# A change to a kernel

A Trainium2 kernel in Tile. Each change is traced through the code before it is run; then its result is given, and at the end why.

## The inputs

From the reference program:

~~~python
D_MODEL = 1024
BATCH = 1
SEQ = 512
DEPTH = 1
RET_HEADS = 4
RET_DK = 64
RET_DV = 128
RET_QK = RET_HEADS * RET_DK
RET_V = RET_HEADS * RET_DV
CHUNK = 128
FOX_HEADS = 8
FOX_DH = 64
FOX_W = FOX_HEADS * FOX_DH
Q_BLOCK = 128
D_FF = -(-8 * D_MODEL // (3 * 256)) * 256
ROPE_BASE = 10000.0
EPS = 1e-6
IN_SIZES = (RET_QK, RET_QK, RET_V, RET_V, FOX_W, FOX_W, FOX_W, FOX_HEADS, D_MODEL, D_MODEL)
IN_COLS = sum(IN_SIZES)
kernel_name = "hybrid_retention_fox_gated_block"
_drawn_inputs = setup_inputs
def setup_inputs(seed: int = 0) -> dict:
    key = jax.random.key(seed)
    ks = jax.random.split(key, 16)
    f32 = jnp.float32
    nrm = lambda k, shp: jax.random.normal(k, shp, f32)
    L = DEPTH
    return {
        "x": nrm(ks[0], (BATCH, SEQ, D_MODEL)),
        "g_mix": 1.0 + 0.02 * nrm(ks[1], (L, D_MODEL)),
        "w_in": nrm(ks[2], (L, D_MODEL, IN_COLS)) * D_MODEL ** -0.5,
        "b_forget": 1.0 + 0.5 * nrm(ks[3], (L, FOX_HEADS)),
        "g_ret_norm": 1.0 + 0.02 * nrm(ks[4], (L, RET_V)),
        "w_ret_o": nrm(ks[5], (L, RET_V, D_MODEL)) * RET_V ** -0.5,
        "g_fox_q": 1.0 + 0.02 * nrm(ks[6], (L, FOX_DH)),
        "g_fox_k": 1.0 + 0.02 * nrm(ks[7], (L, FOX_DH)),
        "w_fox_o": nrm(ks[8], (L, FOX_W, D_MODEL)) * FOX_W ** -0.5,
        "w_out": nrm(ks[9], (L, D_MODEL, D_MODEL)) * D_MODEL ** -0.5,
        "g_ffn": 1.0 + 0.02 * nrm(ks[10], (L, D_MODEL)),
        "w_gate": nrm(ks[11], (L, D_MODEL, D_FF)) * D_MODEL ** -0.5,
        "w_up": nrm(ks[12], (L, D_MODEL, D_FF)) * D_MODEL ** -0.5,
        "w_down": nrm(ks[13], (L, D_FF, D_MODEL)) * D_FF ** -0.5,
    }
def setup_inputs(seed=0):
    import zlib
    import numpy as np
    out = dict(_drawn_inputs(seed))
    spreads = {}
    factors = {'g_mix': 3.226, 'g_ret_norm': 8.0, 'g_fox_q': 8.0, 'g_fox_k': 8.0, 'g_ffn': 11.645}
    for name, (base, spread) in spreads.items():
        noise = np.random.default_rng([zlib.crc32(name.encode()), seed]).standard_normal(out[name].shape)
        drawn = base * np.exp(spread * noise) if base else spread * noise
        out[name] = __import__('jax').numpy.asarray(drawn.astype(out[name].dtype))
    for name, factor in factors.items():
        out[name] = (out[name] * factor).astype(out[name].dtype)
    return out
~~~

## The kernel

This version passes the check below.

~~~python
import math
from contextlib import ExitStack
import numpy as np
import concourse.bass as bass
import concourse.tile as tile
from concourse import mybir
from concourse._compat import with_exitstack
F32 = mybir.dt.float32
F32R = mybir.dt.float32r
I32 = mybir.dt.int32
BF16 = mybir.dt.bfloat16
AF = mybir.ActivationFunctionType
ALU = mybir.AluOpType
AX = mybir.AxisListType
P = 128
D = 1024
S = 512
NT = S // P
NK = D // P
RH, RDK, RDV = 4, 64, 128
FH, FD = 8, 64
CB = (0, 128, 384, 768, 1280)
DFF = 2816
NF = DFF // P
EPS = 1e-6
WARM = 9
NEG = -1e30
C_GMIX = 0
C_GFFN = C_GMIX + NK
C_BF = C_GFFN + NK
C_GQ = C_BF + FH
C_GK = C_GQ + 1
C_ZETA = C_GK + 1
C_GCH = C_ZETA + RH
C_EARLY = C_GCH + 2
T_ID = 0
T_TRI = T_ID + P
T_MASK = T_TRI + P
C_TAB = T_MASK + P
C_COS = 0
C_SIN = C_COS + NT * 2 * 32
C_DEC = C_SIN + NT * 2 * 32
C_GRET = C_DEC + RH * P
C_XI = C_GRET + RH * RDV
C_LATE = C_XI + 2 * P
@with_exitstack
def block_kernel(ctx: ExitStack, tc, x, xT, c_early, c_tab, c_late, w_qf, w_tok, w_a, w_y, w_o, w_gu, w_dn, out):
    nc = tc.nc
    PS = bass.MemoryType.PSUM
    tt, ts, stt = nc.vector.tensor_tensor, nc.vector.tensor_scalar, nc.vector.scalar_tensor_tensor
    act, mm = nc.scalar.activation, nc.tensor.matmul
    def f32(ap):
        return ap.bitcast(F32)
    cst = tc.alloc_tile_pool(name="cst", bufs=1, side="left")
    wp = tc.alloc_tile_pool(name="wp", bufs=1, side="left")
    hp = tc.alloc_tile_pool(name="hp", bufs=1, side="left")
    ftok = tc.alloc_tile_pool(name="ftok", bufs=1, side="left")
    rtok = tc.alloc_tile_pool(name="rtok", bufs=1, side="left")
    drp = tc.alloc_tile_pool(name="drp", bufs=1, space=bass.MemoryType.DRAM)
    rwk = tc.alloc_tile_pool(name="rwk", bufs=2, side="left")
    sm = ctx.enter_context(tc.tile_pool(name="sm", bufs=2, side="right"))
    orp = tc.alloc_tile_pool(name="orp", bufs=1, side="right")
    ps = tc.alloc_tile_pool(name="ps", bufs=2, space=PS)
    def bank(tag):
        return ps.tile([P, 512], F32, name=tag, tag=tag, bufs=2)
    ce = cst.tile([P, C_EARLY], F32, name="ce")
    warm = cst.tile([P, 512], BF16, name="warm")
    nc.vector.memset(warm, 0.0)
    nc.scalar.copy(out=warm[:, 0:1], in_=warm[:, 1:2])
    nc.sync.dma_start(out=ce, in_=c_early)
    ctab = cst.tile([P, C_TAB], F32, name="ctab")
    ident, tri, mask = (ctab[:, o:o + P] for o in (T_ID, T_TRI, T_MASK))
    def rsqrt(dst, ss, inv_n, shape, nm, pool=None):
        v = (pool or sm).tile(shape, F32, name=nm + "v", tag=nm + "v", bufs=1 if pool else 2)
        yi = (pool or sm).tile(shape, I32, name=nm + "y", tag=nm + "y", bufs=1 if pool else 2)
        a = (pool or sm).tile(shape, F32, name=nm + "a", tag=nm + "a", bufs=1 if pool else 2)
        y = yi.bitcast(F32)
        ts(out=v, in0=ss, scalar1=inv_n, scalar2=EPS, op0=ALU.mult, op1=ALU.add)
        ts(out=yi, in0=v.bitcast(I32), scalar1=1, scalar2=None, op0=ALU.logical_shift_right)
        ts(out=yi, in0=yi, scalar1=-1.0, scalar2=float(0x5F3759DF), op0=ALU.mult, op1=ALU.add)
        for i in range(3):
            stt(out=a, in0=y, scalar=-0.5, in1=y, op0=ALU.mult, op1=ALU.mult)
            tt(out=a, in0=a, in1=v, op=ALU.mult)
            stt(out=dst if i == 2 else y, in0=a, scalar=1.5, in1=y, op0=ALU.add, op1=ALU.mult)
    for _ in range(WARM):
        mm(bank("tp"), lhsT=warm[:, 0:P], rhs=warm, start=True, stop=True)
    WU = 1040
    RAW, WB = 2, 5
    def load_w(src, width=1024):
        raw = wp.tile([P, WU], F32, name="raw", tag="raw", bufs=RAW)
        nc.sync.dma_start(out=raw[:, :width], in_=src)
        return raw
    def split_raw(raw, width=1024, gain=None):
        h = wp.tile([P, WU], F32R, name="wh", tag="wh", bufs=WB)
        l = wp.tile([P, WU], F32R, name="wl", tag="wl", bufs=WB)
        if gain is None:
            nc.scalar.copy(out=h[:, :width], in_=raw[:, :width])
            tt(out=l[:, :width], in0=raw[:, :width], in1=f32(h)[:, :width], op=ALU.subtract)
        else:
            w = width // len(gain)
            for i, g in enumerate(gain):
                sl = slice(i * w, (i + 1) * w)
                act(out=h[:, sl], in_=raw[:, sl], func=AF.Copy, scale=g)
                stt(out=l[:, sl], in0=raw[:, sl], scalar=g, in1=f32(h)[:, sl], op0=ALU.mult, op1=ALU.subtract)
        return h, l
    def split_w(src, width=1024, gain=None):
        return split_raw(load_w(src, width), width, gain)
    def gmix(k):
        return ce[:, C_GMIX + k:C_GMIX + k + 1]
    def gffn(k):
        return ce[:, C_GFFN + k:C_GFFN + k + 1]
    def three(o, sh, sl, mh, ml, first, last):
        mm(o, lhsT=sh, rhs=mh, start=first, stop=False)
        mm(o, lhsT=sh, rhs=ml, start=False, stop=False)
        mm(o, lhsT=sl, rhs=mh, start=False, stop=last)
    def split_ps(src, h, l):
        nc.scalar.copy(out=h, in_=src)
        tt(out=l, in0=src, in1=f32(h), op=ALU.subtract)
    xh = hp.tile([P, NK, S], F32R, name="xh")
    xl = hp.tile([P, NK, S], F32R, name="xl")
    ss1 = cst.tile([P, NT], F32, name="ss1")
    rstd1 = cst.tile([P, NT], F32, name="rstd1")
    xf = [rtok.tile([P, 4, S], F32, name="xf", tag=f"rtok{i}") for i in range(2)]
    xs = [ftok.tile([P, 2, D], F32, name="xs", tag=n) for n in ("qf", "kf")]
    raws = [wp.tile([P, WU], F32, name="raw", tag="raw", bufs=RAW) for u in range(2)]
    spare = ftok.tile([P, 2, 1024], F32, name="spare", tag="vf")
    raws += [spare[:, u, :] for u in range(2)]
    first_units = [[wp.tile([P, WU], F32R, name=n, tag=n, bufs=WB) for n in ("wh", "wl")] for u in range(4)]
    for k in range(NK):
        u, cs = k // 2, slice(k % 2 * 512, k % 2 * 512 + 512)
        raw, xk, (h, l) = raws[u][:, cs], xf[k // 4][:, k % 4, :], first_units[u]
        nc.sync.dma_start(out=raw, in_=w_tok[2, u, :, cs])
        nc.sync.dma_start(out=xk, in_=xT[:, k, :])
        act(out=h[:, cs], in_=raw, func=AF.Copy, scale=gmix(k))
        nc.vector.tensor_copy(out=xh[:, k, :], in_=xk)
        stt(out=l[:, cs], in0=raw, scalar=gmix(k), in1=f32(h)[:, cs], op0=ALU.mult, op1=ALU.subtract)
        tt(out=xl[:, k, :], in0=xk, in1=f32(xh)[:, k, :], op=ALU.subtract)
    accs = [bank(("sc", "av")[t // 2]) for t in range(NT)]
    for k in range(NK):
        h, l = first_units[k // 2]
        cs = slice(k % 2 * 512, k % 2 * 512 + 512)
        for t in range(NT):
            tq = slice(t * P, (t + 1) * P)
            three(accs[t], xh[:, k, tq], xl[:, k, tq], h[:, cs], l[:, cs], k == 0, k == NK - 1)
    ahead = [load_w(w_tok[3, u]) for u in range(2)]
    for t2 in range(2):
        nc.sync.dma_start(out=xs[t2], in_=x[t2 * 256:(t2 + 1) * 256].rearrange("(t p) d -> p t d", p=P))
    for t in range(NT):
        junk = ftok.tile([P, D], BF16, name="junk", tag="sq", bufs=1)
        act(out=junk, in_=xs[t // 2][:, t % 2, :], func=AF.Square, accum_out=ss1[:, t:t + 1])
    rsqrt(rstd1, ss1, 1.0 / D, [P, NT], "n1")
    nc.sync.dma_start(out=ctab, in_=c_tab)
    cl = rtok.tile([P, C_LATE], F32, name="cl")
    nc.sync.dma_start(out=cl, in_=c_late)
    ones = cst.tile([P, P], F32, name="ones")
    nc.gpsimd.memset(ones, 1.0)
    gq = cst.tile([P, 1], F32, name="gq")
    nc.gpsimd.tensor_scalar_mul(gq, ce[:, C_GQ:C_GQ + 1], FD ** -0.5)
    gk = ce[:, C_GK:C_GK + 1]
    def broadcast_cols(r, dst):
        pb = bank("tp")
        for t in range(NT):
            rb = sm.tile([P, P], F32, name="rb", tag="rb")
            ts(out=rb, in0=ones, scalar1=r[:, t:t + 1], scalar2=None, op0=ALU.mult)
            nc.tensor.transpose(out=pb[:, t * P:(t + 1) * P], in_=rb, identity=ident)
        nc.scalar.copy(out=dst, in_=pb)
    def tok_group(src, evac, cuts=((0, 512),), ahead=()):
        width = 2 * cuts[-1][1]
        us = [split_raw(ahead[u] if u < len(ahead) else load_w(src[u], width), width, [gmix(2 * u), gmix(2 * u + 1)]) for u in range(4)]
        us = [(h[:, :width].rearrange("p (k c) -> p k c", k=2), l[:, :width].rearrange("p (k c) -> p k c", k=2)) for h, l in us]
        for t in range(NT):
            tq = slice(t * P, (t + 1) * P)
            accs = []
            for a, b in cuts:
                acc = bank("acc")
                for k in range(NK):
                    h, l = us[k // 2]
                    three(acc[:, :b - a], xh[:, k, tq], xl[:, k, tq], h[:, k % 2, a:b], l[:, k % 2, a:b], k == 0, k == NK - 1)
                accs.append(acc)
            evac(t, accs)
    def evac_to(dst, func):
        def f(t, accs):
            act(out=dst[:, t, :], in_=accs[0], func=func, scale=rstd1[:, t:t + 1])
        return f
    rz = rtok.tile([P, NT, 512], F32, name="rz", tag="rz")
    vr = rtok.tile([P, NT, 512], F32, name="vr", tag="rtok0")
    gs = rtok.tile([P, NT, 512], F32, name="gs", tag="rtok1")
    for t in range(NT):
        evac_to(rz, AF.Copy)(t, accs[t:])
    tok_group(w_tok[3], evac_to(vr, AF.Copy), ahead=ahead)
    tok_group(w_tok[4], evac_to(gs, AF.Silu))
    orh = orp.tile([P, RH, S], F32R, name="orh")
    orl = orp.tile([P, RH, S], F32R, name="orl")
    cosv = cl[:, C_COS:C_SIN].rearrange("p (t a o d) -> p t a o d", t=NT, a=2, o=1)
    sinv = cl[:, C_SIN:C_DEC].rearrange("p (t a o d) -> p t a o d", t=NT, a=2, o=1)
    dec = cl[:, C_DEC:C_GRET]
    gret = cl[:, C_GRET:C_XI]
    xiT = cl[:, C_XI:C_LATE].rearrange("p (a q) -> p a q", a=2)
    st = None
    for t in range(NT):
        gp = nc.gpsimd
        z5 = rz[:, t, :].rearrange("p (a h s d) -> p a h s d", a=2, h=RH, s=2)
        z1, z2 = z5[:, :, :, 0, :], z5[:, :, :, 1, :]
        c = cosv[:, t].broadcast_to([P, 2, RH, 32])
        s = sinv[:, t].broadcast_to([P, 2, RH, 32])
        rot = rwk.tile([P, 512], F32, name="rot", tag="rot")
        r5 = rot.rearrange("p (a h s d) -> p a h s d", a=2, h=RH, s=2)
        ta = rwk.tile([P, 2, RH, 32], F32, name="ta", tag="ta", bufs=1)
        tb = rwk.tile([P, 2, RH, 32], F32, name="tb", tag="tb", bufs=1)
        gp.tensor_tensor(out=ta, in0=z1, in1=c, op=ALU.mult)
        gp.tensor_tensor(out=tb, in0=z2, in1=s, op=ALU.mult)
        gp.tensor_tensor(out=r5[:, :, :, 0, :], in0=ta, in1=tb, op=ALU.subtract)
        td = rwk.tile([P, 2, RH, 32], F32, name="td", tag="ta", bufs=1)
        tcc = rwk.tile([P, 2, RH, 32], F32, name="tcc", tag="tb", bufs=1)
        gp.tensor_tensor(out=tcc, in0=z1, in1=s, op=ALU.mult)
        gp.tensor_tensor(out=td, in0=z2, in1=c, op=ALU.mult)
        gp.tensor_tensor(out=r5[:, :, :, 1, :], in0=tcc, in1=td, op=ALU.add)
        kz = rwk.tile([P, 256], F32, name="kz", tag="kz")
        gp.tensor_tensor(out=kz.rearrange("p (h d) -> p h d", h=RH), in0=rot[:, 256:512].rearrange("p (h d) -> p h d", h=RH),
                         in1=ce[:, C_ZETA:C_ZETA + RH].rearrange("p (h o) -> p h o", o=1).broadcast_to([P, RH, RDK]), op=ALU.mult)
        gp.tensor_tensor(out=gs[:, t, :], in0=gs[:, t, :], in1=gret, op=ALU.mult)
        rT = rwk.tile([P, 6, P], F32, name="rT", tag="rT")
        pt = bank("tp")
        for j in range(4):
            nc.tensor.transpose(out=pt[:, j * P:(j + 1) * P], in_=rot[:, j * P:(j + 1) * P], identity=ident)
        nc.scalar.copy(out=rT[:, 0:4, :], in_=pt.rearrange("p (j q) -> p j q", j=4))
        tt(out=rT[:, 4:6, :], in0=rT[:, 0:2, :], in1=xiT, op=ALU.mult)
        sT = rwk.tile([P, 512], F32, name="sT", tag="sT")
        o = [None, None]
        for e in range(2):
            rows = slice(e * 64, (e + 1) * 64)
            sp = bank("sc")
            for a in range(2):
                mm(sp[:, a * P:(a + 1) * P], lhsT=rT[rows, 2 + a, :], rhs=rT[rows, a, :], start=True, stop=True)
            tt(out=sT[:, e * 256:(e + 1) * 256], in0=sp[:, 0:256], in1=dec[:, e * 256:(e + 1) * 256], op=ALU.mult)
            o[e] = bank("av")
            for a in range(2):
                h = 2 * a + e
                os = slice(a * P, (a + 1) * P)
                mm(o[e][:, os], lhsT=sT[:, (2 * e + a) * P:(2 * e + a + 1) * P], rhs=vr[:, t, h * P:(h + 1) * P], start=True, stop=t == 0)
                if t:
                    mm(o[e][:, os], lhsT=rT[rows, 4 + a, :], rhs=st[rows, a, :], start=False, stop=True)
        o = [o[h % 2][:, (h // 2) * P:(h // 2 + 1) * P] for h in range(RH)]
        if t < NT - 1:
            kv = bank("tp")
            for h in range(RH):
                rows = slice((h % 2) * 64, (h % 2 + 1) * 64)
                mm(kv[rows, (h // 2) * P:(h // 2 + 1) * P], lhsT=kz[:, h * RDK:(h + 1) * RDK], rhs=vr[:, t, h * P:(h + 1) * P], start=True, stop=True)
            sn = rwk.tile([P, 2, P], F32, name="sn", tag="sn")
            if t == 0:
                nc.vector.tensor_copy(out=sn, in_=kv[:, 0:256].rearrange("p (a e) -> p a e", a=2))
            else:
                for a in range(2):
                    stt(out=sn[:, a, :], in0=st[:, a, :], scalar=ce[:, C_GCH + a:C_GCH + a + 1], in1=kv[:, a * P:(a + 1) * P], op0=ALU.mult, op1=ALU.add)
            st = sn
        mv = sm.tile([P, RH, 2], F32, name="mv", tag="mv")
        bs = sm.tile([P, RH, 6], F32, name="bs", tag="bs")
        r4 = sm.tile([P, RH], F32, name="r4", tag="r4")
        for h in range(RH):
            nc.vector.bn_stats(out=bs[:, h, :], in_=o[h])
            nc.vector.bn_aggr(out=mv[:, h, :], in_=bs[:, h, :])
        rsqrt(r4, mv[:, :, 1], 1.0, [P, RH], "n4")
        og = rwk.tile([P, 512], F32, name="og", tag="og", bufs=1)
        for h in range(RH):
            hs = slice(h * P, (h + 1) * P)
            ts(out=og[:, hs], in0=o[h], scalar1=mv[:, h, 0:1], scalar2=r4[:, h:h + 1], op0=ALU.subtract, op1=ALU.mult)
        tt(out=og, in0=og, in1=gs[:, t, :], op=ALU.mult)
        pt = bank("tp")
        for h in range(RH):
            nc.tensor.transpose(out=pt[:, h * P:(h + 1) * P], in_=og[:, h * P:(h + 1) * P], identity=ident)
        tq = slice(t * P, (t + 1) * P)
        split_ps(pt.rearrange("p (h q) -> p h q", h=RH), orh[:, :, tq], orl[:, :, tq])
    vf = ftok.tile([P, NT, FH * FD], F32, name="vf", tag="vf")
    qf = ftok.tile([P, NT, FH * FD], F32, name="qf", tag="qf")
    kf = ftok.tile([P, NT, FH * FD], F32, name="kf", tag="kf")
    fz = ftok.tile([P, NT, FH], F32, name="fz")
    def norm_heads(z):
        sq = ftok.tile([P, 512], F32, name="sq", tag="sq", bufs=1)
        act(out=sq, in_=z, func=AF.Square)
        s8 = sm.tile([P, FH], F32, name="s8", tag="s8")
        r8 = sm.tile([P, FH], F32, name="r8", tag="r8")
        nc.vector.tensor_reduce(out=s8, in_=sq.rearrange("p (h d) -> p h d", h=FH), axis=AX.X, op=ALU.add)
        rsqrt(r8, s8, 1.0 / FD, [P, FH], "n8")
        z3 = z.rearrange("p (h d) -> p h d", h=FH)
        nc.gpsimd.tensor_tensor(out=z3, in0=z3, in1=r8.rearrange("p (h o) -> p h o", o=1).broadcast_to([P, FH, FD]), op=ALU.mult)
    def evac_qf(t, accs):
        a, b = accs
        sc = rstd1[:, t:t + 1]
        act(out=qf[:, t, 0:256], in_=a[:, 0:256], func=AF.Copy, scale=sc)
        act(out=qf[:, t, 256:512], in_=b[:, 0:256], func=AF.Copy, scale=sc)
        stt(out=fz[:, t, :], in0=b[:, 256:264], scalar=sc, in1=ce[:, C_BF:C_BF + FH], op0=ALU.mult, op1=ALU.add)
        norm_heads(qf[:, t, :])
    def evac_kf(t, accs):
        act(out=kf[:, t, :], in_=accs[0], func=AF.Copy, scale=rstd1[:, t:t + 1])
        norm_heads(kf[:, t, :])
    tok_group(w_qf, evac_qf, ((0, 256), (256, 520)))
    fzf = fz.rearrange("p t h -> p (t h)")
    fa = ftok.tile([P, NT * FH], F32, name="fa")
    lf = ftok.tile([P, NT, FH], F32, name="lf")
    lff = lf.rearrange("p t h -> p (t h)")
    stt(out=fa, in0=fzf, scalar=-1.0, in1=fzf, op0=ALU.mult, op1=ALU.max)
    act(out=fa, in_=fa, func=AF.Exp, scale=-1.0)
    act(out=fa, in_=fa, func=AF.Ln, bias=1.0)
    stt(out=lff, in0=fzf, scalar=0.0, in1=fa, op0=ALU.min, op1=ALU.subtract)
    cps = bank("tp")
    mm(cps[:, :NT * FH], lhsT=tri, rhs=lff, start=True, stop=False)
    for j in range(NT - 1):
        mm(cps[:, (j + 1) * FH:NT * FH], lhsT=ones, rhs=lf[:, j:j + 1, :].broadcast_to([P, NT - 1 - j, FH]), start=False, stop=j == NT - 2)
    cs = ftok.tile([P, NT, FH], F32, name="cs")
    nc.vector.tensor_copy(out=cs, in_=cps[:, 0:NT * FH].rearrange("p (t h) -> p t h", t=NT))
    pc = bank("tp")
    for t in range(NT):
        nc.tensor.transpose(out=pc[0:FH, t * P:(t + 1) * P], in_=cs[:, t, :], identity=ident)
    cT = ftok.tile([FH, S], F32, name="cT")
    nc.vector.tensor_scalar_mul(cT, pc[0:FH, :], -1.0)
    cd = drp.tile([FH, S], F32, name="cd")
    nc.sync.dma_start(out=cd, in_=cT)
    tok_group(w_tok[1], evac_kf)
    rwk.release()
    rtok.release()
    fwk = tc.alloc_tile_pool(name="fwk", bufs=2, side="left")
    ofp = tc.alloc_tile_pool(name="ofp", bufs=1, side="right")
    sgp = tc.alloc_tile_pool(name="sgp", bufs=1, side="right")
    r1 = sgp.tile([P, S], F32, name="r1")
    ofh = ofp.tile([P, 4, S], F32R, name="ofh")
    ofl = ofp.tile([P, 4, S], F32R, name="ofl")
    def fox_bias(h):
        cb = fwk.tile([P, CB[-1]], F32, name="cb", tag="cb", bufs=2)
        for i in range(NT):
            nc.sync.dma_start(out=cb[:, CB[i]:CB[i + 1]], in_=cd[h:h + 1, :(i + 1) * P].broadcast_to([P, (i + 1) * P]))
        for i in range(NT):
            d = slice(CB[i + 1] - P, CB[i + 1])
            nc.gpsimd.tensor_tensor(out=cb[:, d], in0=cb[:, d], in1=mask, op=ALU.add)
        return cb
    def fox_scores(a):
        tq = [fwk.tile([P, S], F32R, name="tq", tag=f"tq{e}", bufs=1) for e in range(2)]
        tk = [fwk.tile([P, S], F32R, name="tk", tag=f"tk{e}", bufs=1) for e in range(2)]
        kl = fwk.tile([P, S], F32R, name="kl", tag="kl", bufs=1)
        ra, rb = slice(0, FD), slice(FD, P)
        pk = bank("tp")
        for t in range(NT):
            nc.tensor.transpose(out=pk[:, t * P:(t + 1) * P], in_=kf[:, t, a * P:(a + 1) * P], identity=ident)
        pq = bank("tp")
        for t in range(NT):
            nc.tensor.transpose(out=pq[:, t * P:(t + 1) * P], in_=qf[:, t, a * P:(a + 1) * P], identity=ident)
        for e, (r, o) in enumerate(((ra, rb), (rb, ra))):
            act(out=tk[e][r], in_=pk[r], func=AF.Copy, scale=gk[r])
            act(out=tq[e][r], in_=pq[r], func=AF.Copy, scale=gq[r])
            act(out=tk[e][o], in_=pk[r], func=AF.Copy, scale=gk[r])
            stt(out=kl[r], in0=pk[r], scalar=gk[r], in1=f32(tk[e])[r], op0=ALU.mult, op1=ALU.subtract)
            stt(out=tq[e][o], in0=pq[r], scalar=gq[r], in1=f32(tq[e])[r], op0=ALU.mult, op1=ALU.subtract)
        pTs = []
        for e, r in enumerate((ra, rb)):
            cb = fox_bias(2 * a + e)
            pT = fwk.tile([P, 5 * 384], F32, name="pT", tag="pT", bufs=3)
            pTs.append(pT)
            for i in range(NT):
                n = (i + 1) * P
                m = max(n, 256)
                qs = slice(i * P, n)
                sc = bank("sc")
                mm(sc[:, :m], lhsT=tq[e][:, qs], rhs=tk[e][:, :m], start=True, stop=False)
                mm(sc[:, :m], lhsT=tq[e][r, qs], rhs=kl[r, :m], start=False, stop=True)
                pr = fwk.tile([P, S], F32, name="pr", tag="pr", bufs=3)
                nm = sm.tile([P, 1], F32, name="nm", tag="nm", bufs=4)
                rs = sm.tile([P, 1], F32, name="rs", tag="rs", bufs=4)
                ri = sm.tile([P, 1], F32, name="ri", tag="ri", bufs=4)
                nc.vector.tensor_tensor_reduce(out=pr[:, :n], in0=cb[:, CB[i]:CB[i + 1]], in1=sc[:, :n], scale=-1.0, scalar=3e38,
                                               op0=ALU.add, op1=ALU.min, accum_out=nm)
                act(out=pr[:, :n], in_=pr[:, :n], func=AF.Exp, scale=-1.0, bias=nm, accum_out=rs)
                nc.vector.reciprocal(out=ri, in_=rs)
                ts(out=pr[:, :n], in0=pr[:, :n], scalar1=ri, scalar2=None, op0=ALU.mult)
                pt = bank("tp")
                for j in range(i + 1):
                    nc.tensor.transpose(out=pt[:, j * P:(j + 1) * P], in_=pr[:, j * P:(j + 1) * P], identity=ident)
                dst = pT_block(pT, i)
                src = pt[:, :n].rearrange("p (j q) -> p j q", j=i + 1)
                if i == 3:
                    nc.vector.tensor_copy(out=dst, in_=src)
                else:
                    nc.scalar.copy(out=dst, in_=src)
        return pTs
    def pT_block(pT, i):
        return pT[:, i * P:i * P + (i + 1) * 384].rearrange("p (j c) -> p j c", c=384)[:, :, 0:P]
    def fox_values(a, pTs):
        av = bank("av")
        for j in range(NT):
            for e in range(2):
                mm(av[e * FD:(e + 1) * FD, j * P:], lhsT=vf[:, j, (2 * a + e) * FD:(2 * a + e + 1) * FD],
                   rhs=pTs[e][:, j * 512:j * 384 + 512], start=j == 0, stop=j == NT - 1)
        split_ps(av, ofh[:, a, :], ofl[:, a, :])
    pTs = fox_scores(0)
    tok_group(w_tok[0], evac_to(vf, AF.Copy))
    broadcast_cols(rstd1, r1)
    fox_values(0, pTs)
    for a in range(1, 4):
        fox_values(a, fox_scores(a))
    def feat(src_units, mh, ml, nk, m2, acc):
        kk = 0
        for h, l in src_units:
            hv, lv = (v[:, :1024].rearrange("p (k c) -> p k c", k=4) for v in (h, l))
            for k in range(4):
                fs = slice(m2 * P, (m2 + 1) * P)
                three(acc, hv[:, k, fs], lv[:, k, fs], mh[:, kk, :], ml[:, kk, :], kk == 0, kk == nk - 1)
                kk += 1
    sig = {}
    def gates(mp):
        for g in range(2):
            us = [split_w(w_a[g, mp, u], 1024, [gmix(4 * u + i) for i in range(4)]) for u in range(2)]
            for m2 in range(2):
                acc = bank("acc")
                feat(us, xh, xl, NK, m2, acc)
                sg = sgp.tile([P, S], F32, name="sg", tag="sg", bufs=5)
                tt(out=sg, in0=acc, in1=r1, op=ALU.mult)
                sig[g, 2 * mp + m2] = sg
    gates(0)
    fwk.release()
    ftok.release()
    mgp = tc.alloc_tile_pool(name="mgp", bufs=1, side="left")
    mgh = mgp.tile([P, NK, S], F32R, name="mgh")
    mgl = mgp.tile([P, NK, S], F32R, name="mgl")
    for mp in range(4):
        if mp > 0:
            gates(mp)
        ur = [split_w(w_y[0, mp])]
        uf = [split_w(w_y[1, mp])]
        for m2 in range(2):
            m = 2 * mp + m2
            ar = bank("sc")
            feat(ur, orh, orl, 4, m2, ar)
            af = bank("av")
            feat(uf, ofh, ofl, 4, m2, af)
            s0, s1 = sig[0, m], sig[1, m]
            act(out=s0, in_=s0, func=AF.Sigmoid)
            act(out=s1, in_=s1, func=AF.Sigmoid)
            tt(out=s0, in0=ar, in1=s0, op=ALU.mult)
            tt(out=s1, in0=af, in1=s1, op=ALU.mult)
            tt(out=s0, in0=s0, in1=s1, op=ALU.add)
            nc.scalar.copy(out=mgh[:, m, :], in_=s0)
            tt(out=mgl[:, m, :], in0=s0, in1=f32(mgh)[:, m, :], op=ALU.subtract)
    sgp.release()
    ofp.release()
    orp.release()
    xp = tc.alloc_tile_pool(name="xp", bufs=1, side="right")
    xgh = xp.tile([P, NK, S], F32R, name="xgh")
    xgl = xp.tile([P, NK, S], F32R, name="xgl")
    x1 = xp.tile([P, NK, S], F32, name="x1")
    r2 = xp.tile([P, S], F32, name="r2")
    sqs = xp.tile([P, S], F32, name="sqs")
    for mp in range(4):
        us = [split_w(w_o[mp, u]) for u in range(2)]
        for m2 in range(2):
            m = 2 * mp + m2
            acc = bank(("acc", "av")[m2])
            feat(us, mgh, mgl, NK, m2, acc)
            xn = x1[:, m, :]
            tt(out=xn, in0=acc, in1=f32(xl)[:, m, :], op=ALU.add)
            tt(out=xn, in0=xn, in1=f32(xh)[:, m, :], op=ALU.add)
            act(out=xgh[:, m, :], in_=xn, func=AF.Copy, scale=gffn(m))
            stt(out=xgl[:, m, :], in0=xn, scalar=gffn(m), in1=f32(xgh)[:, m, :], op0=ALU.mult, op1=ALU.subtract)
            sq2 = xp.tile([P, S], F32, name="sq2", tag="sq2", bufs=2)
            act(out=sq2 if m else sqs, in_=xn, func=AF.Square)
            if m:
                nc.gpsimd.tensor_tensor(out=sqs, in0=sqs, in1=sq2, op=ALU.add)
    pb = bank("tp")
    mm(pb, lhsT=ones, rhs=sqs, start=True, stop=True)
    rsqrt(r2, pb, 1.0 / D, [P, S], "n2", xp)
    mgp.release()
    hp.release()
    fp = tc.alloc_tile_pool(name="fp", bufs=1, side="left")
    pf = fp.tile([P, NF, S], F32, name="pf")
    turn = 0
    for fp2 in range(NF // 2):
        gts = []
        us = [split_w(w_gu[0, fp2, u]) for u in range(2)]
        for m2 in range(2):
            acc = bank(("acc", "sc", "av")[turn % 3])
            turn += 1
            feat(us, xgh, xgl, NK, m2, acc)
            gt = fp.tile([P, S], F32, name="gt", tag="fa", bufs=5)
            tt(out=gt, in0=acc, in1=r2, op=ALU.mult)
            act(out=gt, in_=gt, func=AF.Silu)
            gts.append(gt)
        us = [split_w(w_gu[1, fp2, u]) for u in range(2)]
        for m2 in range(2):
            acc = bank(("acc", "sc", "av")[turn % 3])
            turn += 1
            feat(us, xgh, xgl, NK, m2, acc)
            up = fp.tile([P, S], F32, name="up", tag="fb", bufs=5)
            tt(out=up, in0=acc, in1=r2, op=ALU.mult)
            nc.gpsimd.tensor_tensor(out=pf[:, 2 * fp2 + m2, :], in0=up, in1=gts[m2], op=ALU.mult)
    accs = [bank(("tp", "acc", "sc", "av")[b // 2]) for b in range(8)]
    TAIL = 4
    parts = []
    def down(k, m):
        h, l, ph, pl = parts[k]
        fs = slice(m * P, (m + 1) * P)
        three(accs[m], h[:, fs], l[:, fs], ph, pl, k == 0, k == NF - 1)
    for k in range(NF):
        h, l = split_w(w_dn[k])
        ph = fp.tile([P, S], F32R, name="ph", tag="fa", bufs=5)
        pl = fp.tile([P, S], F32R, name="pl", tag="fb", bufs=5)
        nc.scalar.copy(out=ph, in_=pf[:, k, :])
        tt(out=pl, in0=pf[:, k, :], in1=f32(ph), op=ALU.subtract)
        parts.append((h, l, ph, pl))
        if k < NF - TAIL:
            for b in range(8):
                down(k, b)
    for m in range(NK):
        for k in range(NF - TAIL, NF):
            down(k, m)
        ot = fp.tile([P, S], F32, name="ot", tag="fa", bufs=5)
        tt(out=ot, in0=accs[m], in1=x1[:, m, :], op=ALU.add)
        nc.sync.dma_start(out=out[m * P:(m + 1) * P, :], in_=ot)
    fp.release()
    xp.release()
    ps.release()
    drp.release()
    wp.release()
    cst.release()
def _constants():
    f = np.float32
    half = RDK // 2
    inv = (f(1.0) / (f(10000.0) ** (np.arange(half, dtype=f) / f(half)))).astype(f)
    ang = (np.arange(S, dtype=f)[:, None] * inv[None, :]).astype(f).astype(np.float64)
    lg = np.log1p(-(2.0 ** (-5.0 - np.arange(RH)))).astype(f)
    idx = np.arange(P, dtype=f)
    ex = lambda a: np.exp(a.astype(f).astype(np.float64)).astype(f)
    def rope(a):
        a = a.astype(f).reshape(NT, P, half).transpose(1, 0, 2)
        return np.stack([a, a * f(RDK ** -0.5)], 2).reshape(P, NT * 2 * half)
    diff = idx[None, :] - idx[:, None]
    dec = [np.where(diff >= 0, ex(np.maximum(diff, 0) * lg[h]), 0).astype(f) for h in range(RH)]
    xi = np.stack([np.concatenate([np.tile(ex((idx + f(1)) * lg[2 * a + e]), (RDK, 1)) for e in range(2)]) for a in range(2)], 1).reshape(P, 2 * P)
    zeta = np.stack([ex((f(P - 1) - idx) * lg[h]) for h in range(RH)], 1)
    gch = ex(f(P) * lg)
    gchp = np.stack([np.repeat(gch[2 * a:2 * a + 2], 64) for a in range(2)], 1)
    tri = np.triu(np.ones((P, P), f))
    mask = np.where(idx[None, :] <= idx[:, None], 0, NEG).astype(f)
    return {
        "ident": np.eye(P, dtype=f), "xi": xi, "zeta": zeta, "gch": gchp, "tri": tri, "mask": mask,
        "cos": rope(np.cos(ang)), "sin": rope(np.sin(ang)), "dec": np.concatenate([dec[0], dec[2], dec[1], dec[3]], 1),
    }
_CONST = _constants()
_OUTS = [((D, S), "float32")]
def _layout(i):
    a = {k: np.asarray(v) for k, v in i.items()}
    f = np.float32
    early = np.concatenate([
        a["g_mix"][0].reshape(NK, P).T, a["g_ffn"][0].reshape(NK, P).T,
        np.broadcast_to(a["b_forget"][0], (P, FH)),
        np.tile(a["g_fox_q"][0], 2)[:, None], np.tile(a["g_fox_k"][0], 2)[:, None], _CONST["zeta"], _CONST["gch"]], 1)
    tab = np.concatenate([_CONST["ident"], _CONST["tri"], _CONST["mask"]], 1)
    late = np.concatenate([_CONST["cos"], _CONST["sin"], _CONST["dec"], np.broadcast_to(a["g_ret_norm"][0], (P, RH * RDV)), _CONST["xi"]], 1)
    w = a["w_in"][0]
    def tok(m):
        return m.reshape(4, 2, P, m.shape[1]).transpose(0, 2, 1, 3).reshape(4, P, -1)
    def fm(m):
        k, n = m.shape
        return m.reshape(k // 512, 4, P, n // 256, 256).transpose(3, 0, 2, 1, 4).reshape(n // 256, k // 512, P, 1024)
    r = {
        "x": a["x"][0], "xT": a["x"][0].T.reshape(NK, P, S).transpose(1, 0, 2),
        "c_early": early, "c_tab": tab, "c_late": late,
        "w_qf": tok(np.concatenate([w[:, 1536:2048], w[:, 3072:3080]], 1)),
        "w_tok": np.stack([tok(w[:, c:c + 512]) for c in (2560, 2048, 0, 512, 1024)]),
        "w_a": np.stack([fm(w[:, 3080:4104]), fm(w[:, 4104:5128])]),
        "w_y": np.stack([fm(a["w_ret_o"][0])[:, 0], fm(a["w_fox_o"][0])[:, 0]]),
        "w_o": fm(a["w_out"][0]),
        "w_gu": np.stack([fm(a["w_gate"][0]), fm(a["w_up"][0])]),
        "w_dn": a["w_down"][0].reshape(NF, P, D),
    }
    return {k: np.ascontiguousarray(v) for k, v in r.items()}
def kernel(**inputs):
    import concourse.bacc as _bacc
    from concourse.bass_utils import run_bass_kernel_spmd as _run
    nc = _bacc.Bacc("TRN2", target_bir_lowering=False, num_devices=1)
    arrays, args = {}, []
    for name, v in _layout(inputs).items():
        arrays[f"in_{name}_dram"] = v
        args.append(nc.dram_tensor(f"in_{name}_dram", v.shape, mybir.dt.from_np(v.dtype), kind="ExternalInput").ap())
    for i, (shape, dtype) in enumerate(_OUTS):
        args.append(nc.dram_tensor(f"out_{i}_dram", shape, mybir.dt.from_np(np.dtype(dtype)), kind="ExternalOutput").ap())
    with tile.TileContext(nc) as tc:
        block_kernel(tc, *args)
    r = _run(nc, [arrays], core_ids=[0])
    return r.results[0]["out_0_dram"].T.reshape(1, S, D)
~~~

## The check

Each version is built for the chip and then run in the instruction-level simulator with its race detector on. The run must end, and the outputs must be finite and agree with the reference within bounds. A version can fail by a data race, a semaphore race, a deadlock, NaN or inf, wrong values, a read of memory that it has not written, or a refusal by the build. The simulator fills memory that was never written with NaN and refuses most reads of bytes that still belong to an earlier tile. Tile gives a tile its slot at its first write; tiles of one tag take their slots in the order in which the code first writes them, while other ready work may be reordered; a deadlock over slots is found when the kernel is built. The race detector takes semaphore waits and drains, with what follows from them, as order. Queue order serves between TensorE's matmuls and transposes, except in the row-tile case below; on another engine it does not order a compute instruction's write after an earlier compute instruction's read, whatever the distance. It also counts as data races, when nothing orders them, two engines on one PSUM bank and 32-partition quadrant, reads included; two matmuls from different row tiles of one tiling mode into one bank and quadrant; and two Pool instructions in which different Q7 cores both read or both write the same 16 partitions, the cores being counted from each operand's start partition. A wait on an engine's compute instruction covers its earlier compute instructions. Most reads of SBUF or PSUM bytes last written under another tensor's name are refused, padding included.

## Change 1, to the kernel above

~~~diff
--- before.py
+++ after.py
@@ -49,6 +49,8 @@
     PS = bass.MemoryType.PSUM
     tt, ts, stt = nc.vector.tensor_tensor, nc.vector.tensor_scalar, nc.vector.scalar_tensor_tensor
     act, mm = nc.scalar.activation, nc.tensor.matmul
+    def after(ins, prev):
+        tc.add_manual_dep(ins.ins, prev.ins.name, mybir.DependencyInfo(mybir.DependencyClass.NoSync, mybir.DependencyReason.DATA), reason="tables")
     def f32(ap):
         return ap.bitcast(F32)
     cst = tc.alloc_tile_pool(name="cst", bufs=1, side="left")
@@ -85,7 +87,7 @@
     for _ in range(WARM):
         mm(bank("tp"), lhsT=warm[:, 0:P], rhs=warm, start=True, stop=True)
     WU = 1040
-    RAW, WB = 2, 5
+    RAW, WB, SG = 2, 5, 6
     def load_w(src, width=1024):
         raw = wp.tile([P, WU], F32, name="raw", tag="raw", bufs=RAW)
         nc.sync.dma_start(out=raw[:, :width], in_=src)
@@ -346,7 +348,7 @@
         for e, (r, o) in enumerate(((ra, rb), (rb, ra))):
             act(out=tk[e][r], in_=pk[r], func=AF.Copy, scale=gk[r])
             act(out=tq[e][r], in_=pq[r], func=AF.Copy, scale=gq[r])
-            act(out=tk[e][o], in_=pk[r], func=AF.Copy, scale=gk[r])
+            nc.gpsimd.tensor_copy(out=tk[e][o], in_=f32(tk[e])[r])
             stt(out=kl[r], in0=pk[r], scalar=gk[r], in1=f32(tk[e])[r], op0=ALU.mult, op1=ALU.subtract)
             stt(out=tq[e][o], in0=pq[r], scalar=gq[r], in1=f32(tq[e])[r], op0=ALU.mult, op1=ALU.subtract)
         pTs = []
@@ -367,7 +369,7 @@
                 ri = sm.tile([P, 1], F32, name="ri", tag="ri", bufs=4)
                 nc.vector.tensor_tensor_reduce(out=pr[:, :n], in0=cb[:, CB[i]:CB[i + 1]], in1=sc[:, :n], scale=-1.0, scalar=3e38,
                                                op0=ALU.add, op1=ALU.min, accum_out=nm)
-                act(out=pr[:, :n], in_=pr[:, :n], func=AF.Exp, scale=-1.0, bias=nm, accum_out=rs)
+                last_exp = act(out=pr[:, :n], in_=pr[:, :n], func=AF.Exp, scale=-1.0, bias=nm, accum_out=rs)
                 nc.vector.reciprocal(out=ri, in_=rs)
                 ts(out=pr[:, :n], in0=pr[:, :n], scalar1=ri, scalar2=None, op0=ALU.mult)
                 pt = bank("tp")
@@ -379,7 +381,7 @@
                     nc.vector.tensor_copy(out=dst, in_=src)
                 else:
                     nc.scalar.copy(out=dst, in_=src)
-        return pTs
+        return pTs, last_exp
     def pT_block(pT, i):
         return pT[:, i * P:i * P + (i + 1) * 384].rearrange("p (j c) -> p j c", c=384)[:, :, 0:P]
     def fox_values(a, pTs):
@@ -389,12 +391,13 @@
                 mm(av[e * FD:(e + 1) * FD, j * P:], lhsT=vf[:, j, (2 * a + e) * FD:(2 * a + e + 1) * FD],
                    rhs=pTs[e][:, j * 512:j * 384 + 512], start=j == 0, stop=j == NT - 1)
         split_ps(av, ofh[:, a, :], ofl[:, a, :])
-    pTs = fox_scores(0)
+    pTs, last_exp = fox_scores(0)
     tok_group(w_tok[0], evac_to(vf, AF.Copy))
     broadcast_cols(rstd1, r1)
     fox_values(0, pTs)
     for a in range(1, 4):
-        fox_values(a, fox_scores(a))
+        pTs, last_exp = fox_scores(a)
+        fox_values(a, pTs)
     def feat(src_units, mh, ml, nk, m2, acc):
         kk = 0
         for h, l in src_units:
@@ -410,7 +413,7 @@
             for m2 in range(2):
                 acc = bank("acc")
                 feat(us, xh, xl, NK, m2, acc)
-                sg = sgp.tile([P, S], F32, name="sg", tag="sg", bufs=5)
+                sg = sgp.tile([P, S], F32, name="sg", tag="sg", bufs=SG)
                 tt(out=sg, in0=acc, in1=r1, op=ALU.mult)
                 sig[g, 2 * mp + m2] = sg
     gates(0)
@@ -431,8 +434,8 @@
             af = bank("av")
             feat(uf, ofh, ofl, 4, m2, af)
             s0, s1 = sig[0, m], sig[1, m]
-            act(out=s0, in_=s0, func=AF.Sigmoid)
-            act(out=s1, in_=s1, func=AF.Sigmoid)
+            for sg in (s0, s1):
+                after(act(out=sg, in_=sg, func=AF.Sigmoid), last_exp)
             tt(out=s0, in0=ar, in1=s0, op=ALU.mult)
             tt(out=s1, in0=af, in1=s1, op=ALU.mult)
             tt(out=s0, in0=s0, in1=s1, op=ALU.add)
~~~

### Trace

**Step 1. The hunks, in order.**
- `after(ins, prev)` is added: a NoSync edge through `tc.add_manual_dep`.
- `RAW, WB, SG = 2, 5, 6`: a new constant. No tile is resized here.
- `tk[e][o]` is now written by `nc.gpsimd.tensor_copy` from `f32(tk[e])[r]`, where ACT wrote it from PSUM `pk[r]`. Tags `tk0` and `tk1`, 64 partitions by 512.
- `last_exp` keeps the Exp instruction. `fox_scores` returns `pTs, last_exp`.
- Both call sites unpack the pair.
- Tag `sg` in `sgp` goes from `bufs=5` to `bufs=SG`, that is 6.
- Both Sigmoid ACTs get `after(..., last_exp)`.

**Step 2. The edge from Exp to Sigmoid.**
`last_exp` is rebound in each pass of e and i. After the a=1..3 loop it names a=3, e=1, i=3, the last Exp traced. Can the edge close a cycle? That Exp needs `cb`, `sc`, `pr` and `nm`, none of which comes from `sig`, `sg` or a later tile. The Sigmoid lies later on the same engine, so a NoSync edge asks only for queue order, and ACT is strict FIFO. The data waits for `sg` still come from its DVE writer. The loop variable `sg` in the last hunk shadows nothing read later: `s0` and `s1` keep their names. Whether `act` returns an object with `.ins` is not in the printed lines.

**Step 3. The Pool copy: operands.**
For e=0, r is 0..63 and o is 64..127; for e=1 they swap. Source and destination are both SBUF, so GpSimd may reach them (it could not have read `pk`). The source bytes come from `act(out=tk[e][r], ...)`, two lines earlier under the same tile name. The output is F32R from an F32 view, and the values were already rounded by ACT. The old line computed the same `pk*gk` with the same rounding, so the values agree. The matmul `rhs=tk[e][:, :m]` reads all 128 rows, both halves written.

**Step 4. The Pool copy: ordering.**
ACT write to Pool read is a tracked RAW. Pool write to PE read is tracked too. `stt` for `kl` reads rows r, which Pool only reads. At a=1, `tk0` (bufs=1) gets its slot at ACT's write, after the release that depends on all accessors of the a=0 tile, the Pool copy included.

Different Q7 cores matter here: counted from each operand's start, lanes 0..63 of the copy belong to cores 0..3, although the destination for e=0 is 64..127. Which older Pool instructions touched those bytes through cores 4..7? The space under `fwk` was `rtok` and `rwk`, where Pool wrote `rot`, `kz` and `gs` from partition 0. ACT's first write into `tk` waits on the release of that space, and the Pool copy waits on ACT, so a semaphore chain orders them.

Against the neighbouring `cb[:, d]` adds, which use cores 4..7 on partitions 64..127, the bytes differ. If the check's rule is applied to partitions alone, without overlapping bytes, this pair would be suspect; the printed text leaves that open.

**Step 5. One more `sg` slot: the space at its peak.**
Does the sixth 2048-byte buffer fit? `gates(0)` writes four `sg` tiles before `fwk.release()` and `ftok.release()`, so `sgp` coexists with `fwk`, `ftok`, `hp`, `wp` and `cst` on the left, and `sm`, `orp` and `ofp` on the right. Bytes per partition, with small tiles padded to 32:
- `cst`: ce 128, warm 1024, ctab 1536, ss1 32, rstd1 32, ones 512, gq 32 = 3296.
- `wp`: 4160 × (2 + 5 + 5) = 49920.
- `hp`: 2 × 16384 = 32768.
- `ftok`: qf, kf, vf 3 × 8192; sq 2048; fz, fa, lf, cs 512; cT 2048 = 29184.
- `fwk`: cb 2 × 5120; tq0, tq1, tk0, tk1 8192; kl 2048; pT 3 × 7680; pr 3 × 2048 = 49664.

Left: 164832.
- `sm`: n1 192, rb 1024, mv 64, bs 192, r4 64, n4 192, s8 64, r8 64, n8 192, nm/rs/ri 384 = 2432.
- `orp`: 16384. `ofp`: 16384.
- `sgp`: r1 2048 + 6 × 2048 = 14336.

Right: 49536. The sum is 214368.

The Trainium skill's SBUF page gives 224 KiB active less 16 KiB of DMA-descriptor scratch, about 208 KiB usable, which is 212992. The sum is 1376 over. With five buffers it was 212320, 672 under, so the passing version does fit this same limit.

**Step 6. Can the overrun be avoided?**
Padding is not the cause: the padded tiles among these account for only a few hundred bytes, and dropping all padding does not recover 1376. `rwk` and `rtok` are already released before `fwk` is allocated, and are not in the sum. `mgp` comes only after `fwk` and `ftok` go, so it is not in it either. Could the sixth slot be taken only later? A tag's slots belong to its pool, and `sgp` is allocated with `fwk` live; a pool's size is its tags times `bufs`. Lazy placement of single slots is not shown in the printed lines.

Other peaks are lower: the retention phase sums to about 188 KB and the FFN phase to about 185 KB.

**Step 7. Slot order for `sg`.**
`gates(mp)` makes four tiles, and they are consumed in pairs per m. With six slots instead of five, fewer writes wait on releases, so no new deadlock arises.

**Step 8. Weighing.**
The dependency edge and return values close. The Pool copy closes on the tracked dependencies, with a small residue in the wording of the core rule. The space total exceeds the usable 208 KiB by 1376 bytes on every schedule, and it is met at build before any run. The forecast is a refusal for lack of SBUF space; the main doubt is the builder's exact limit, given as approximate.

Verdict before the run: the build refuses it (chance of passing: 23 in 100).

### Result

The version was refused by the build.

~~~text
ValueError: Not enough space for pool "sgp" with 14 kb per partition, max_allocated=0 in MemoryType.SB. There was 12.5 kb per partition left
  Pool allocated at kernel.py:325
  line 587, in kernel: block_kernel(tc, *args)
~~~

## Trying a fix

Step 5 found this. `SG` of 6 makes `sgp` 14336 bytes, the message's 14 kb, against 12.5 kb left beside `fwk` and `ftok`. About 1.5 kb must go; `cT`, 2048 bytes and dead after its copy to `cd`, can live in `rtok`.

~~~diff
--- before.py
+++ after.py
@@ -314,5 +314,5 @@
     for t in range(NT):
         nc.tensor.transpose(out=pc[0:FH, t * P:(t + 1) * P], in_=cs[:, t, :], identity=ident)
-    cT = ftok.tile([FH, S], F32, name="cT")
+    cT = rtok.tile([FH, S], F32, name="cT")
     nc.vector.tensor_scalar_mul(cT, pc[0:FH, :], -1.0)
     cd = drp.tile([FH, S], F32, name="cd")
~~~

`rtok` is released before `sgp` exists, so 2048 bytes come free there and the retention total stays the same. The release waits for the DMA into `cd`. The refusal may have hidden a race: the new Pool copy serves partitions 64..127 with cores 0..3, while the `cb[:, d]` adds serve them with cores 4..7. The rule names partitions, not bytes, and no printed wait orders the two. This weighs heavily. Chance of passing: 36 in 100.

The patched version passed the check.

The run confirms that moving `cT` cures the overrun with `SG` still 6; the patched version was not run on a chip. By the trace's count the peak returns to 212320 bytes. In exchange, tiles of `fwk` laid over `cT` wait for its DMA into `cd`. The feared race of the Pool copy with the `cb[:, d]` adds was not reported. Dropping `pr` to two slots would also free 2048 bytes, untested.

## Why change 1 failed

The rule is that a pool reserves all its slots, tags times `bufs`, at its allocation, beside every pool then live. The limit is the one that the Trainium skill's SBUF page gives, about 208 KiB per partition. Before the change, five `sg` slots left 672 bytes of it free by step 5's count, less than the sixth slot takes.

On a chip. The build refuses this version, so no program exists and nothing reaches a chip.

The trace in hindsight. The forecast of a refusal was right, and step 5 decided it by adding in bytes the pools live around `sgp`. Its pool sums recount to the same total, 214368. Its "1376 over" becomes 1536 if the message's 12.5 kb is exact; the 160 bytes between them may be rounding or a slightly smaller limit, which the message does not tell.

The refusal settles, as far as this verdict needs, the doubt of step 8 about the builder's limit, and that of step 6 about lazy placement: the whole pool is reserved at allocation.

The residue in step 4, the `nc.gpsimd.tensor_copy` across partition halves, is in the patched version too and drew no complaint. Step 2 left `.ins` to unseen lines; the patched version uses it and builds.

To carry over. When a change raises `bufs` on a pool, add up in bytes every pool live at that pool's allocation, and again at each later allocation made while it lives, against about 208 KiB per partition: with only about half a kilobyte spare, one extra 2 KiB slot is refused.
